# A change to a kernel

A Trainium2 kernel in raw Bass. Each change is traced through the code before it is run; then its result is given, and at the end why.

## The inputs

From the reference program:

~~~python
D_MODEL = 1024
BATCH = 1
SEQ = 256
DEPTH = 2
N_MIXERS = 2
N_MLSTM_LAYERS = (DEPTH + N_MIXERS - 1) // N_MIXERS
N_ATTN_LAYERS = DEPTH // N_MIXERS
MLSTM_HEADS = 4
MLSTM_QK_DIM = D_MODEL // (2 * MLSTM_HEADS)
MLSTM_V_DIM = D_MODEL // MLSTM_HEADS
MLSTM_CHUNK = 128
MLSTM_N_GATES = 4 * MLSTM_HEADS
MLSTM_IN_WIDTH = 2 * MLSTM_HEADS * MLSTM_QK_DIM + 2 * D_MODEL + MLSTM_N_GATES
FGATE_BIAS_LO = 3.0
FGATE_BIAS_HI = 6.0
ATTN_HEAD_DIM = 64
ATTN_Q_HEADS = D_MODEL // ATTN_HEAD_DIM
ATTN_KV_HEADS = 4
ATTN_GROUP = ATTN_Q_HEADS // ATTN_KV_HEADS
WINDOW = 128
ATTN_BLOCK = 128
ATTN_IN_WIDTH = (ATTN_Q_HEADS + 2 * ATTN_KV_HEADS) * ATTN_HEAD_DIM
ROPE_THETA = 10000.0
D_FF = -(-(8 * D_MODEL) // (3 * 256)) * 256
EPS = 1e-6
DEPTH_2 = 1
N_META = 16
BLOCK_Q = 128
RMS_EPS = 1e-6
MLA_HEADS = 16
MLA_Q_RANK = 256
MLA_KV_RANK = 128
MLA_NOPE_DIM = 64
MLA_ROPE_DIM = 32
MLA_V_DIM = 64
MLA_WIDTH = MLA_HEADS * MLA_V_DIM
FOX_HEADS = 16
FOX_HEAD_DIM = 64
def setup_inputs(seed=0):
    out = dict(first_inputs(seed))
    for name, value in second_inputs(seed + 1).items():
        if name != "x":
            out[name + "_2"] = value
    return out
def setup_inputs(seed=0):
    import zlib
    import numpy as np
    out = dict(_drawn_inputs(seed))
    spreads = {}
    factors = {'mlstm_norm_w': 3.129, 'attn_sink': 40.634, 'norm_ffn_w': 3.12}
    for name, (base, spread) in spreads.items():
        noise = np.random.default_rng([zlib.crc32(name.encode()), seed]).standard_normal(out[name].shape)
        drawn = base * np.exp(spread * noise) if base else spread * noise
        out[name] = __import__('jax').numpy.asarray(drawn.astype(out[name].dtype))
    for name, factor in factors.items():
        out[name] = (out[name] * factor).astype(out[name].dtype)
    return out
~~~

## The kernel

This version passes the check below. Parts that the changes do not touch are left out, as marked.

~~~python
from contextlib import ExitStack
import numpy as np
import concourse.bass as bass
from concourse import mybir
from concourse.alu_op_type import AluOpType as ALU
F32 = mybir.dt.float32
F32R = mybir.dt.float32r
I32 = mybir.dt.int32
ACT = mybir.ActivationFunctionType
AX = mybir.AxisListType.X
P = 128
R = 2
S = P * R
M = 16
L = M + S
D = 1024
KT = D // P
CH = 512
EPS = 1e-6
# ... lines 20 to 22 left out
HD = 64
NH = 16
# ... lines 25 to 27 left out
C_FFN = (8, 24)
C_AKV, C_AQ, C_AOUT = 19, 20, 22
C_C0, C_FK, C_FQ, C_FV, C_ZM, C_GA, C_BRM, C_ZF, C_GB, C_BRF, C_OUT = 35, 36, 38, 40, 42, 43, 46, 48, 49, 52, 54
N_CHUNKS = 56
STRIDE = {"zm": 2, "ga": 2, "zf": 3, "gb": 1}
U_GATES, U_DOWN, U_K, U_V, U_Q = 0, (1, 23), 45, 46, 47
# ... lines 34 to 47 left out
NG = 4
# ... lines 49 to 52 left out
RIDERS = [[("fk", b), ("fk", b + 1)] for b in range(FK_EARLY, 8, 2)]
# ... lines 54 to 60 left out
TAIL_KEYS = [("brf", c, r) for c in range(2) for r in range(R)]
GROUP = 8
GROUP_ENDS = {GROUP: 0, 2 * GROUP: 1, 3 * GROUP: 2, 2 * NH - 1: 3}
FOX_PAIRS = range(NH - 1, 2 * NH - 1, 2)
def acc_plan():
    keys = [("mq", i) for i in range(2)]
    keys += [(n, c, r) for n in ("mv", "mo", "mout") for c in range(2) for r in range(R)]
    keys += [("ffn0", f, r) for f in range(FB) for r in range(R)]
    keys += [("av",), ("ak",)] + [("aq", j) for j in range(NG)]
    keys += [("aout", c, r) for c in range(2) for r in range(R)]
    keys += [("ffn1", f, r) for f in range(FB) for r in range(R)]
    keys += [("c0", t) for t in range(3)] + [("fk", b) for b in range(FK_EARLY)]
    keys += [("uk", p) for p in range(8) if p % 4 < 2] + [("uv", t, c) for t in range(3) for c in range(2)]
    keys += [("uq", 0)]
    keys += [("uq", 1), ("uq", 2)]
    for n in range(2 * NH):
        keys += RIDERS[n]
    keys += TAIL_KEYS + [("out", c, r) for c in range(2) for r in range(R)]
    assert len(set(keys)) == len(keys)
    return {k: n for n, k in enumerate(keys)}
USE = acc_plan()
OUT_PARTS = ((0, slice(0, D)), (1, slice(0, CH)), (1, slice(CH, D)))
A_HALVES = {0: (C_AOUT, 0), 4: (C_AOUT, 1), 7: (C_AOUT + 1, 0)}
ST_TILES = {"m_out": 8, "f0": 8, "x1": 8, "a_out": 8, "f1": 8, "u": 8, "cqkv": 3, "o_mla": 8, "o_fox": 8, "mixed": 8}
LAST = {("fk", 3): C_FK, ("fk", 7): C_FK + 1, ("fq", 3): C_FQ, ("fq", 7): C_FQ + 1}
for _name, _c in (("mv", C_MV), ("mout", C_MOUT), ("aout", C_AOUT), ("zm", C_ZM), ("brm", C_BRM),
                  ("ga", C_GA), ("zf", C_ZF), ("brf", C_BRF), ("gb", C_GB), ("out", C_OUT)):
    for _j in range(2):
        LAST[(_name, _j, 1)] = _c + _j * STRIDE.get(_name, 1)
for _j in range(2):
# ... lines 91 to 93 left out
for _n, _keys in enumerate(RIDERS):
    if LAST.get(_keys[-1], N_CHUNKS) + 2 < N_CHUNKS and _n + 1 < 2 * NH:
        _c = LAST[_keys[-1]] + 2
        _at = _n + (len(_keys) == 2)
        HALVES.setdefault(_at, []).append((_c, 0))
        HALVES.setdefault(_at + (_c != C_FK + 3), []).append((_c, 1))
ZN = {k: i for i, k in enumerate([("zm", c, r) for c in range(2) for r in range(R)] + [("zf", c, r) for c in range(2) for r in range(R)])}
def z_count(i):
    return i + 1 + (4 if i >= 4 else 0)
ST = {}
_at = 0
for _name, _n in ST_TILES.items():
# ... lines 106 to 112 stand in the diff
        def sb(name, shape, dt=F32):
            return ctx.enter_context(nc.sbuf_tensor(name, shape, dt))
        def sem(name):
            return ctx.enter_context(nc.semaphore(name))
        bank = [ctx.enter_context(nc.psum_tensor(f"bank{i}", [P, 512], F32)) for i in range(8)]
        acc, tp = bank[0:2], bank[2:4]
        sc_bank, as_bank = (bank[4], bank[3]), (bank[2], bank[3], bank[4], bank[6])
        def tp_bank(n):
            return bank[2] if ST["o_mla"] <= n < ST["o_fox"] + FOX_EARLY else tp[n % 2]
        w_raw = sb("w_raw", [P, 2, 4, CH])
        w_hi = sb("w_hi", [P, 2, KT, CH], F32R)
        w_lo = sb("w_lo", [P, 2, KT, CH], F32R)
        s_raw = sb("s_raw", [P, 2, D])
        s_hi = sb("s_hi", [P, 2, D], F32R)
        s_lo = sb("s_lo", [P, 2, D], F32R)
        h = sb("h", [P, R, D])
# ... lines 129 to 134 left out
        stat = sb("stat", [P, 32])
# ... lines 136 to 138 left out
        def ar(off, *shape):
            n = int(np.prod(shape))
            v = arena[:, off:off + n]
            names = "abcd"[:len(shape)]
            if len(shape) == 1:
                return v
            return v.rearrange(f"p ({' '.join(names)}) -> p {' '.join(names)}", **dict(zip(names[1:], shape[1:])))
# ... lines 146 to 155 left out
        XN = ar(4224, R, D)
        xt = ar(0, KT, S)
        mqT, mkT, m_kn = ar(0, H0, S), ar(1024, H0, S), ar(2048, R, H0, DK)
        v_aug, o_gate = ar(6272, R, H0, VW), ar(8336, R, D)
# ... lines 160 to 175 left out
        cosT, sinT, a_o = ar(14720, S), ar(14976, S), ar(6272, R, D)
# ... lines 177 to 179 left out
        pos_i = ar(11648, S).bitcast(I32)
        a_sm, a_pt = (ar(4224, NG, R, S), ar(9344, NG, R, S)), ar(15744, 2, 4, P)
        fkT, fqT, f_v, f_vm = ar(0, 8, L), ar(2176, 8, S), s_raw[:, :, :], ar(6272, D)
        kT, v_m, v_mm = ar(7296, NH, L), ar(11648, R, D), ar(13696, D)
        o_fox, y_mix = ar(7296, R, D), ar(9344, R, D)
        q_h, sm, pt = ar(14720, 2, S), ar(15232, 2, 416), ar(16064, 640)
        meta_p = [ar(off, R, GROUP * M) for off in (5760, 6016, 14720, 14976)]
        vu_rows, vf_rows = ar(1088, D)[0:M, :], [ar(4736, CH)[32 * c:32 * c + M, :] for c in range(2)]
        meta_v = [v_mm[:, 0:CH], v_mm[:, CH:D], f_vm[:, 0:CH], f_vm[:, CH:D]]
        root_p = stat[:, 8:24].rearrange("p (r a) -> p r a", r=R)
        b2c, b2k = ar(16704, L + S), ar(15232, L + P)
        c_mask, q_tab, k_tab, k_sum = b2c[:, 0:L], b2c[:, L:], b2k[:, 0:L], b2k[:, L:]
        cn, cqn = ar(11648, 3, KC0), ar(11648 + 3 * KC0, 3, 384)
        out_sq = ar(11648, CH)
        fv_rest, META_G = ffn_nat[:, :, :, :].rearrange("p a r n -> p (a r n)")[:, 0:CH], 5
        g_last = lambda t, n: t[:, 2 * L:2 * L + 3 * M * n].rearrange("p (k t) -> p k t", k=n)
# ... lines 196 to 201 stand in the diff
        o_mla = XN
        ffn_flat = ffn_nat[:, :, :, :].rearrange("p a r n -> p (a r n)")
        ncum = ffn_flat[0:NH, 512:512 + L]
        cum_hl, cum_sel = g_hi[:, 0:L], g_lo[:, 0:NH]
        r_row = ffn_nat[:, :, :, :].rearrange("p a r n -> p (a r n)")[:, 0:L]
        z_t = ffn_nat[:, :, :, :].rearrange("p a r n -> p a (r n)")
        row_g = ar(6272, D)
        x_landed, w_first = [sem("x_landed0"), sem("x_landed1")], sem("w_first")
        q_hi_ok, q_lo_ok, r0_ok, r0_ps, gates_ps, mk_ps, mk_ok = (
            sem(n) for n in ("q_hi_ok", "q_lo_ok", "r0_ok", "r0_ps", "gates_ps", "mk_ps", "mk_ok"))
        par_landed, xt_landed = sem("par_landed"), [sem("xt_landed0"), sem("xt_landed1")]
        xt_hi, xt_lo = sem("xt_hi"), sem("xt_lo")
        w_landed = [sem("w_landed0"), sem("w_landed1")]
        w_hi_ok, w_lo_ok = sem("w_hi_ok"), sem("w_lo_ok")
        s_landed = [sem("s_landed0"), sem("s_landed1")]
        s_hi_ok, s_lo_ok, s_used = sem("s_hi_ok"), sem("s_lo_ok"), sem("s_used")
        acc_ready = [sem("acc_ready0"), sem("acc_ready1")]
        acc_free = [sem("acc_free0"), sem("acc_free1")]
        tp_ready, st_hi_ok, st_lo_ok = sem("tp_ready"), sem("st_hi_ok"), sem("st_lo_ok")
        xn_ready = sem("xn_ready")
        h_ready, h_half = sem("h_ready"), sem("h_half")
        av_ok = sem("av_ok")
        um_ok, um_ps, um_g, um_hi, um_lo, ru_ok, ru_ps, rrow_ok = (
# ... lines 225 to 231 stand in the diff
        silu_ok, g_tp, g_hi_ok, g_lo_ok = sem("silu_ok"), sem("g_tp"), sem("g_hi_ok"), sem("g_lo_ok")
        one_ok = sem("one_ok")
        out_landed = sem("out_landed")
        def landed(i):
            return 16 * (i + 1)
        block = ctx.enter_context(nc.Block())
        gr_ok, fa_ok, fe_ok, rows_ok, hl_ok, mc_ps, mc_ok = (sem(n) for n in ("gr_ok", "fa_ok", "fe_ok", "rows_ok", "hl_ok", "mc_ps", "mc_ok"))
        kn_ps, kn_ok, bc_ps, t_ok, in_ps, ei_ok = (sem(n) for n in ("kn_ps", "kn_ok", "bc_ps", "t_ok", "in_ps", "ei_ok"))
        s0_ps, wt_ok, sd_ok, kw_ok, c_ps, c_ok, qi_ok = (sem(n) for n in ("s0_ps", "wt_ok", "sd_ok", "kw_ok", "c_ps", "c_ok", "qi_ok"))
        n_ps, rd_ok, hf_ok, n_done, hs_ok, va_ok = (sem(n) for n in ("n_ps", "rd_ok", "hf_ok", "n_done", "hs_ok", "va_ok"))
        og1_ok = sem("og1_ok")
        n_bank = (bank[6], bank[7], bank[4], bank[6])
        c_bank = (bank[5], bank[7])
        ang_ok, tab_ok, rot_ok, es_in, es_ok = (sem(n) for n in ("ang_ok", "tab_ok", "rot_ok", "es_in", "es_ok"))
        sc_ps, nm_ok, p_ok, pt_ps, pt_ok, ptm_ok, o_ps, o_ok = (
            sem(n) for n in ("sc_ps", "nm_ok", "p_ok", "pt_ps", "pt_ok", "ptm_ok", "o_ps", "o_ok"))
        k_ok, cum_ok = sem("k_ok"), sem("cum_ok")
        f_ps, f1_ok, f2_ok, ncum_ok, kpe_ps, kp_ok, kr_ps = (
            sem(n) for n in ("f_ps", "f1_ok", "f2_ok", "ncum_ok", "kpe_ps", "kp_ok", "kr_ps"))
        th_ok, z_ok, meta_part, xm_ok = sem("th_ok"), sem("z_ok"), sem("meta_part"), sem("xm_ok")
        vm_ok, uk_ps, uk_act, uk_dve = sem("vm_ok"), sem("uk_ps"), sem("uk_act"), sem("uk_dve")
        mp_ok, og_ps, og_ok, hx_ok, vu_ok = sem("mp_ok"), sem("og_ps"), sem("og_ok"), sem("hx_ok"), sem("vu_ok")
        uq_ps, uq_ok = sem("uq_ps"), sem("uq_ok")
        mt_ps, mt_ok = sem("mt_ps"), sem("mt_ok")
        blank_ok, um_landed, fm_landed = sem("blank_ok"), sem("um_landed"), [sem("fm_landed0"), sem("fm_landed1")]
# ... lines 257 to 259 left out
        def _(sp):
# ... lines 261 to 306 left out
            out_rows = out_d.rearrange("(r p) d -> p r d", p=P)
            for i, (r, part) in enumerate(OUT_PARTS):
                sp.wait_ge(z_ok, Z_GATED + i + 1)
                sp.dma_start(out_rows[:, r, part], XN[:, r, part]).then_inc(out_landed, 16)
            sp.wait_ge(out_landed, 16 * len(OUT_PARTS))
        @block.gpsimd
        def _(pool):
            pool.memset(stat[:, :], 1.0).then_inc(one_ok, 1)
# ... lines 315 to 322 left out
            for hh in range(H0):
# ... lines 324 to 339 left out
                pool.wait_ge(acc_free[n % 2], n // 2 + 1)
                og = o_gate[:, hh % 2, hh // 2 * CH:(hh // 2 + 1) * CH]
                pool.tensor_scalar(og, og, 1.0, None, ALU.add).then_inc(og1_ok, 1)
# ... lines 343 to 349 left out
            pool.dma_start(row_g, rows[0]).then_inc(rowg_landed[0], 16)
            pool.wait_ge(hg_ok, R)
            pool.memset(f_vm, 0.0).then_inc(blank_ok, 1)
            pool.wait_ge(tp_ready, ST["cqkv"] + ST_TILES["cqkv"])
# ... lines 354 to 366 left out
            pool.dma_start(row_g, rows[1]).then_inc(rowg_landed[1], 16)
        @block.tensor
        def _(pe):
# ... lines 370 to 373 left out
            def acc_wait(key):
                n = USE[key]
                if n >= 2:
                    pe.wait_ge(acc_free[n % 2], n // 2)
                return acc[n % 2]
            def done(ins, key):
                ins.then_inc(acc_ready[USE[key] % 2], 1)
            def tok_cols(t):
                return slice(0, P) if t == 2 else slice(M + t * P, M + (t + 1) * P)
            def part_a(c, key, t, k0, k1, sh=x_hi, sl=x_lo, n0=0, n1=CH, moved=0):
                bank_ = acc_wait(key) if k0 == 0 else acc[USE[key] % 2]
                cols = tok_cols(t)
                if moved:
                    cols = slice(cols.start - moved, cols.stop - moved)
                for k in range(k0, k1):
                    if k % 4 == 0:
                        pe.wait_ge(w_lo_ok, 2 * c + k // 4 + 1)
                    ins = mm3(bank_[:, 0:n1 - n0], sh[:, k, cols], sl[:, k, cols],
                              w_hi[:, c % 2, k, n0:n1], w_lo[:, c % 2, k, n0:n1], k == 0, k == KT - 1)
                if k1 == KT:
                    done(ins, key)
            def part_meta(c, key, k0, k1):
                bank_ = acc_wait(key) if k0 == 0 else acc[USE[key] % 2]
# ... lines 397 to 404 left out
            def part_b(c, key, b, t0, k0=0, k1=KT):
                bank_ = acc_wait(key) if k0 == 0 else acc[USE[key] % 2]
# ... lines 407 to 413 left out
            def evacuated(*keys):
                for key in keys:
                    pe.wait_ge(acc_free[USE[key] % 2], USE[key] // 2 + 1)
            def to_stationary(name, src, sem_, value, meta=None, ks=None):
# ... lines 418 to 453 left out
            def halves_tile(c, key, b0, k, to=None):
                bank_ = to
                if to is None:
                    bank_ = acc_wait(key) if k == 0 else acc[USE[key] % 2]
# ... lines 458 to 582 left out
            def ffn(layer, mixer, next_st):
                name, c0, u0 = f"ffn{layer}", C_FFN[layer], U_DOWN[layer]
                n0 = USE[(name, 0, 0)]
                def up(f, j, transposes):
                    slot = (c0 + j) % 2
                    for r in range(R):
                        b_ = (n0 + r) % 2
                        pe.wait_ge(acc_free[b_], (n0 + r) // 2 + f)
                        for k in range(KT):
# ... lines 592 to 595 left out
                            cols = tok_cols(r)
# ... lines 597 to 599 left out
                def turn(f):
                    for r in range(R):
                        pe.wait_ge(acc_free[(n0 + r) % 2], (n0 + r) // 2 + f + 1)
# ... lines 603 to 618 left out
                def last_down(f):
                    pe.wait_ge(g_lo_ok, FB * layer + f + 1)
                    for cc in range(2):
                        cols = slice(cc * CH, (cc + 1) * CH)
# ... lines 623 to 635 left out
                def first(k, r):
                    if k % 4 == 0:
                        pe.wait_ge(w_lo_ok, 2 * c0 + k // 4 + 1)
                    cols = tok_cols(r)
                    ins = mm3(acc[(n0 + r) % 2][:, :], x_hi[:, k, cols], x_lo[:, k, cols],
                              w_hi[:, c0 % 2, k, :], w_lo[:, c0 % 2, k, :], k == 0, k == KT - 1)
                    if k == KT - 1:
                        ins.then_inc(acc_ready[(n0 + r) % 2], 1)
                pe.wait_ge(acc_free[n0 % 2], n0 // 2)
                for k in range(KT - 2):
# ... lines 646 to 649 left out
                    for r in range(R):
                        if (k, r) == (0, 1):
                            pe.wait_ge(acc_free[(n0 + 1) % 2], (n0 + 1) // 2)
# ... lines 653 to 674 left out
            def a_value_tiles(k):
                bank_ = acc_wait(("av",)) if k == 0 else acc[USE[("av",)] % 2]
# ... lines 677 to 686 left out
            streamed("x1", residual_rows, {4: lambda: pe.wait_ge(h_ready, 2)},
# ... lines 688 to 794 left out
            def cqkv_turn(*ks):
                to_stationary("cqkv", lambda r, k: cqn[:, 1 + r, k * P:(k + 1) * P], xn_ready, 4,
                              meta=lambda k: cqn[0:M, 0, k * P:(k + 1) * P], ks=ks)
# ... lines 798 to 801 left out
            st_wait("cqkv")
# ... lines 803 to 871 left out
            def values(n, v):
# ... lines 873 to 876 left out
                at = slice(n % GROUP * HD, (n % GROUP + 1) * HD)
# ... lines 878 to 880 left out
            def meta_turn(g):
# ... lines 882 to 884 left out
                pe.wait_ge(st_lo_ok, (ST["o_mla"], ST["o_mla"] + 4, ST["o_mla"] + 8, ST["o_fox"] + FOX_EARLY)[g])
# ... lines 886 to 894 left out
            def rider(key, half):
                kind = key[0]
                if kind in ("fk", "fq"):
                    b = key[1]
                    c = (C_FK if kind == "fk" else C_FQ) + b // 4
                    part_b(c, key, b % 4, 0 if kind == "fk" else M)
                    return
                c = {"fv": C_FV, "zm": C_ZM, "brm": C_BRM, "ga": C_GA, "zf": C_ZF, "brf": C_BRF, "gb": C_GB,
                     "out": C_OUT}[kind] + key[1] * STRIDE.get(kind, 1)
                if kind == "fv" and key[2] == 0:
                    pe.wait_ge(xm_ok, 1)
                    part_meta(c, key, 4 * half, 4 * half + 4)
                    return
                t = key[2] - 1 if kind == "fv" else key[2]
                y = kind in ("brm", "brf")
                part_a(c, key, t, 4 * half, 4 * half + 4, sh=y_hi if y else x_hi, sl=y_lo if y else x_lo,
                       moved=M if y else 0)
# ... lines 912 to 922 left out
            def head_values(n):
                cols = slice(n % NH * HD, (n % NH + 1) * HD)
# ... lines 925 to 979 left out
            def y_tiles(name, src, ready, c, keys, st_hi, st_lo, moved, first):
                for k in range(KT):
                    st_wait(name, k)
                    if first <= k + 2 < KT:
                        if k + 2 in ready:
                            pe.wait_ge(z_ok, ready[k + 2])
                        to_stationary(name, src, None, 0, ks=(k + 2,))
                    for key in keys:
                        part_a(c, key, key[2], k, k + 1, sh=st_hi, sl=st_lo, moved=moved)
            def o_fox_rows(r, k):
                return o_fox[:, r, k * P:(k + 1) * P]
            def mixed_rows(r, k):
                return y_mix[:, r, k * P:(k + 1) * P]
            y_tiles("o_fox", o_fox_rows, {FOX_EARLY: 12}, C_BRF, [("brf", 0, r) for r in range(R)], y_hi, y_lo, M, FOX_EARLY)
            for half in range(2):
                rider(("brf", 1, 0), half)
            to_stationary("mixed", mixed_rows, z_ok, 14, ks=range(2))
            for half in range(2):
                rider(("brf", 1, 1), half)
            y_tiles("mixed", mixed_rows, {4: 16}, C_OUT, [("out", 0, r) for r in range(R)], x_hi, x_lo, 0, 2)
            for r in range(R):
                for half in range(2):
                    rider(("out", 1, r), half)
        @block.scalar
        def _(act):
            def split_main(c, slot):
                for g in range(2):
                    act.wait_ge(w_landed[g], 16 * c + 16)
                    act.activation(w_hi[:, slot, 4 * g:4 * g + 4, :], w_raw[:, g, :, :], ACT.Copy).then_inc(w_hi_ok, 1)
            def split_side(u, after=None):
                act.wait_ge(s_landed[u % 2], 16 * (u // 2 + 1))
                if after is not None:
                    act.wait_ge(acc_ready[USE[after] % 2], USE[after] // 2 + 1)
                act.activation(s_hi[:, u % 2, :], s_raw[:, u % 2, :], ACT.Copy).then_inc(s_hi_ok, 1)
            def acc_in(key):
                n = USE[key]
                act.wait_ge(acc_ready[n % 2], n // 2 + 1)
                return acc[n % 2]
            def freed(ins, key):
                ins.then_inc(acc_free[USE[key] % 2], 1)
                if key in LAST and [key] not in RIDERS and LAST[key] + 2 < N_CHUNKS:
                    split_main(LAST[key] + 2, LAST[key] % 2)
            def carry(out, key, width=CH, scale=1.0, rows=P):
                b = acc_in(key)
                freed(act.activation(out, b[0:rows, 0:width], ACT.Copy, scale=scale), key)
            def meta_in(out, rest, key, width):
                b = acc_in(key)
                act.activation(rest, b[2 * M:3 * M, 0:width], ACT.Copy)
                act.activation(out, b[0:M, 0:width], ACT.Copy).then_inc(acc_free[USE[key] % 2], 1)
                act.drain().then_inc(meta_part, 1)
            def split_st(name, hi, scale=None, a=M, ks=None, after=None):
                for k in range(ST_TILES[name]) if ks is None else ks:
# ... lines 1032 to 1035 left out
                    sc = 1.0 if scale is None else scale(k)
                    act.activation(hi(k), tp_bank(n)[:, a:L], ACT.Copy, scale=sc).then_inc(st_hi_ok, 1)
            def sums(name, src, after, value, scratch=XN):
                act.wait_ge(after, value)
                for r in range(R):
                    ins = act.activation(scratch[:, r, :], src[:, r, :], ACT.Square, accum_out=stat[:, r:r + 1])
                ins.then_inc(ss_ok, 1)
            def x_tile(t, a=M):
                return lambda k: t[:, k, a:L]
            def split_both(name, scale, c, slot, first=0, hi=None):
                for k in range(KT):
                    if k >= first:
                        split_st(name, hi or x_tile(x_hi), scale, ks=(k,))
# ... lines 1049 to 1056 left out
            act.activation(stat[:, 30:31], stat[:, 30:31], ACT.Square)
            act.wait_ge(par_landed, 16)
            for k in range(KT):
                if k in (0, 2):
                    act.wait_ge(xt_landed[k // 2], 16)
                act.activation(x_hi[:, k, M:L], xt[:, k, :], ACT.Copy, scale=pcol("norm_mix0", k)).then_inc(xt_hi, 1)
# ... lines 1063 to 1069 left out
                if k in (5, 6):
# ... lines 1071 to 1073 left out
                    if r:
                        ins.then_inc(ss_ok, 1)
# ... lines 1076 to 1087 left out
            act.activation(row_b[0:H0, :, :], row_b[0:H0, :, :], ACT.Ln, bias=1.0).then_inc(fe_ok, 1)
# ... lines 1089 to 1091 left out
            for c in range(2):
                for r in range(R):
# ... lines 1094 to 1097 left out
                    else:
                        key = ("mv", c, r)
                        act.activation(v_aug[:, r, 2 * c:2 * c + 2, 0:DV], acc_in(key)[:, :], ACT.Copy,
                                       scale=stat[:, 24 + r:25 + r]).then_inc(acc_free[USE[key] % 2], 1)
# ... lines 1102 to 1104 left out
            def squares(hh):
                act.wait_ge(n_done, 2 * hh + 2)
                for r in range(R):
                    ins = act.activation(m_sq[:, 4 * r + hh, :], XN[:, r, hh * DV:(hh + 1) * DV], ACT.Square,
                                         accum_out=stat[:, 4 * (hh // 2) + 2 * r + hh % 2:4 * (hh // 2) + 2 * r + hh % 2 + 1])
                if hh % 2:
                    ins.then_inc(ss_ok, 1)
            def gate_in_0(hh):
                key = ("mo", hh // 2, hh % 2)
                b = acc_in(key)
                freed(act.activation(o_gate[:, hh % 2, hh // 2 * CH:(hh // 2 + 1) * CH], b[:, :], ACT.Tanh,
                                     scale=half_0[:, hh % 2:hh % 2 + 1]), key)
            m2_tile = lambda k: y_hi[:, k, :]
            for hh in range(H0):
# ... lines 1119 to 1138 left out
                for r in range(R):
                    n = 4 * hh + 2 * r
                    act.wait_ge(rd_ok, 2 * hh + r + 1)
                    act.activation(XN[:, r, hh * DV:(hh + 1) * DV], n_bank[2 * r][:, 0:DV], ACT.Copy,
                                   scale=small[:, 2:3]).then_inc(hf_ok, 1)
# ... lines 1144 to 1147 left out
            def mixer_out(name, c, ffn_st, gain):
# ... lines 1149 to 1162 left out
                act.wait_ge(h_ready, 1 if ffn_st == "f0" else 3)
                square(0)
                tile(3)
                square(1).then_inc(ss_ok, 1)
# ... lines 1167 to 1174 left out
            def ffn(layer, after):
                c0, u0, n0 = C_FFN[layer], U_DOWN[layer], USE[(f"ffn{layer}", 0, 0)]
                def gate(f):
                    for r in range(R):
                        act.wait_ge(acc_ready[(n0 + r) % 2], (n0 + r) // 2 + f + 1)
                        act.activation(ffn_nat[:, 0, r, :], acc[(n0 + r) % 2][:, 0:256], ACT.Silu,
                                       scale=stat[:, 24 + r:25 + r]).then_inc(silu_ok, 1)
# ... lines 1182 to 1207 left out
                if layer == 0:
                    act.wait_ge(meta_landed, 16)
                    act.activation(um[0:M, :], hm[0:M, :], ACT.Square, accum_out=stat[0:M, 0:1]).then_inc(ss_ok, 1)
# ... lines 1211 to 1228 left out
            def x1():
                split_st("x1", x_tile(x_hi), lambda k: pcol("norm_mix1", k))
# ... lines 1231 to 1236 left out
            def exps(n, tiles, s0):
                act.wait_ge(nm_ok, n + 1)
                for r in range(R):
                    ins = act.activation(tiles(r), tiles(r), ACT.Exp, bias=small[:, s0 + 2 + r:s0 + 3 + r],
                                         accum_out=small[:, s0 + 4 + r:s0 + 5 + r])
                ins.then_inc(p_ok, 1)
            def a_exps(n):
# ... lines 1244 to 1246 left out
                for r in range(R):
                    t = a_sm[j % 2][:, g, r, :]
                    ins = act.activation(t, t, ACT.Exp, bias=st_[:, 1, r * NG + g:r * NG + g + 1],
                                         accum_out=st_[:, 2, r * NG + g:r * NG + g + 1])
# ... lines 1251 to 1274 left out
            def u_():
# ... lines 1276 to 1283 left out
                square(h[:, 1, :], 1).then_inc(ss_ok, 1)
# ... lines 1285 to 1290 left out
                square(XN[:, 1, :], 3).then_inc(ss_ok, 1)
# ... lines 1292 to 1301 left out
            ins.then_inc(ss_ok, 1)
# ... lines 1303 to 1308 left out
            split_st("cqkv", x_tile(cst_h, 0), lambda k: pcol("q_norm", k), a=0)
# ... lines 1310 to 1338 left out
            def forget_logs():
# ... lines 1340 to 1342 left out
                act.activation(f_row[0:NH, 2, :], f_row[0:NH, 2, :], ACT.Ln, bias=1.0).then_inc(f2_ok, 1)
            def gate_in(key):
                b = acc_in(key)
                if key in ZN:
                    i = ZN[key]
                    if i >= 2:
                        act.wait_ge(z_ok, z_count(i - 2))
                    act.activation(z_t[:, i % 2, :], b[:, :], ACT.Tanh,
                                   scale=half_u[:, key[2]:key[2] + 1]).then_inc(th_ok, 1)
# ... lines 1352 to 1355 left out
                freed(act.activation(out[:, key[2], key[1] * CH:(key[1] + 1) * CH], b[:, :], ACT.Tanh,
                                     scale=half_u[:, key[2]:key[2] + 1]), key)
# ... lines 1358 to 1360 left out
            def rider(key):
                kind = key[0]
                if kind in ("fk", "fq"):
                    if key in LAST:
                        acc_in(key)
                elif kind == "fv":
                    if key[1:] == (0, 0):
                        act.wait_ge(s_lo_ok, N_UNITS)
                    cols = slice(key[1] * CH, (key[1] + 1) * CH)
                    if key[2] == 0:
                        meta_in(vf_rows[key[1]], fv_rest[32 * key[1]:32 * key[1] + M, :], key, CH)
                    else:
                        carry(f_v[:, key[2] - 1, cols], key, scale=scale_u[:, key[2] - 1:key[2]])
                elif kind in ("brm", "brf"):
                    if key in LAST and LAST[key] + 2 < N_CHUNKS:
                        acc_in(key)
                        if [key] not in RIDERS:
                            split_main(LAST[key] + 2, LAST[key] % 2)
                elif kind == "out":
                    carry(o_fox[:, key[2], key[1] * CH:(key[1] + 1) * CH], key)
                else:
                    gate_in(key)
# ... lines 1383 to 1385 left out
            def head_exps(n):
# ... lines 1387 to 1392 left out
                at = slice(n % GROUP * M, (n % GROUP + 1) * M)
                act.activation(meta_p[n // GROUP][:, :, at], kept, ACT.Copy).then_inc(mp_ok, 1)
            head_exps(0)
            head_exps(1)
            for n in range(2 * NH):
                keys = RIDERS[n]
                if n in FOX_PAIRS:
                    head_exps(n + 1)
                if len(keys) == 2:
                    rider(keys[0])
# ... lines 1403 to 1406 left out
                if n in FOX_TURNS:
                    split_st("o_fox", lambda k: y_hi[:, k, :], ks=FOX_TURNS[n])
# ... lines 1409 to 1412 left out
                if keys:
                    rider(keys[-1])
# ... lines 1415 to 1417 left out
                    split_side(U_Q + 2 + n // 4)
                if n == LOGS_AT:
                    forget_logs()
            for g in range(2):
                split_half(C_BRF + 1, (C_BRF + 1) % 2, g)
            split_st("o_fox", lambda k: y_hi[:, k, :], ks=range(4, KT))
            for i, key in enumerate(TAIL_KEYS):
                if i == len(TAIL_KEYS) - 1:
                    split_st("mixed", x_tile(x_hi), lambda k: 0.5, ks=(0, 1))
# ... lines 1427 to 1441 stand in the diff
                for g in range(2):
                    dve.wait_ge(w_hi_ok, 2 * c + g + 1)
                    dve.tensor_tensor(w_lo[:, slot, 4 * g:4 * g + 4, :], w_raw[:, g, :, :],
                                      w_hi[:, slot, 4 * g:4 * g + 4, :], ALU.subtract).then_inc(w_lo_ok, 1)
            def rest_side(u):
                dve.wait_ge(s_hi_ok, u + 1)
                dve.tensor_tensor(s_lo[:, u % 2, :], s_raw[:, u % 2, :], s_hi[:, u % 2, :], ALU.subtract).then_inc(s_lo_ok, 1)
            def after_key(key):
                if key in LAST and [key] not in RIDERS and LAST[key] + 2 < N_CHUNKS:
                    rest_main(LAST[key] + 2, LAST[key] % 2)
            def acc_in(key):
                n = USE[key]
                dve.wait_ge(acc_ready[n % 2], n // 2 + 1)
                return acc[n % 2]
            def rest_st(name, hi, lo, scale=None, a=M, ks=None):
                for k in range(ST_TILES[name]) if ks is None else ks:
                    n = ST[name] + k
                    dve.wait_ge(st_hi_ok, n + 1)
                    src = tp_bank(n)[:, a:L]
                    if scale is None:
                        ins = dve.tensor_tensor(lo(k), src, hi(k), ALU.subtract)
                    else:
                        ins = dve.scalar_tensor_tensor(out=lo(k), in0=src, scalar=scale(k), in1=hi(k),
                                                       op0=ALU.mult, op1=ALU.subtract)
                    ins.then_inc(st_lo_ok, 1)
            def rstd_steps(name, parts, rows=P, first=0, out=24):
                i, n = RMS[name], sum(w for w, _ in parts)
                dve.wait_ge(ss_ok, i + 1)
                at = 0
                for w, width in parts:
                    dve.tensor_scalar(stat[0:rows, 8 + at:8 + at + w], stat[0:rows, first + at:first + at + w], 1.0 / width, EPS, ALU.mult, ALU.add)
                    at += w
                x, y, t = stat[0:rows, 8:8 + n], stat[0:rows, 16:16 + n], stat[0:rows, first:first + n]
                dve.drain()
                dve.tensor_scalar(y.bitcast(I32), x.bitcast(I32), -0.5, float(0x5F3759DF), ALU.mult, ALU.add)
                dve.tensor_scalar(x, x, -0.5, None, ALU.mult)
                for step in range(3):
# ... lines 1479 to 1484 left out
                    dve.scalar_tensor_tensor(out=y if step < 2 else stat[0:rows, out:out + n], in0=t, scalar=1.5, in1=y,
                                             op0=ALU.add, op1=ALU.mult)
# ... lines 1487 to 1490 left out
            def root_col(k):
                return stat[:, 24 + k:25 + k]
# ... lines 1493 to 1497 left out
            def rest_both(name, scale, c, slot, first=0, second=True, hi=None, lo=None):
# ... lines 1499 to 1534 left out
            def scaled_pair(out, b, scale, sem_):
# ... lines 1536 to 1621 left out
            for hh in range(H0):
# ... lines 1623 to 1645 left out
                for r in range(R):
                    for d in range(2):
# ... lines 1648 to 1657 left out
                        if d == 0:
                            dve.reciprocal(small[:, 2:3], small[:, 1:2]).then_inc(rd_ok, 1)
                        else:
# ... lines 1661 to 1666 left out
                            dve.scalar_tensor_tensor(out=xs, in0=b[:, 0:DV], scalar=small[:, 3:4], in1=xs,
                                                     op0=ALU.mult, op1=ALU.add).then_inc(n_done, 1)
            steps = rstd_steps("hs23", [(4, DV)], first=4)
# ... lines 1670 to 1678 left out
            def mixer_out(name, ch, ffn_st, gain):
                for c in range(2):
                    for r in range(R):
# ... lines 1682 to 1686 left out
                        dve.tensor_tensor(hs, hs, b[:, :], ALU.add).then_inc(acc_free[USE[key] % 2], 1)
# ... lines 1688 to 1734 left out
            def meta_rows():
                rstd("meta", [(1, D)], rows=M, out=28)
                dve.tensor_scalar(um[0:M, :], hm[0:M, :], stat[0:M, 28:29], None, ALU.mult).then_inc(um_ok, 1)
            def ffn(layer, first_tiles, after):
                c0, u0, n0 = C_FFN[layer], U_DOWN[layer], USE[(f"ffn{layer}", 0, 0)]
                def product(f, between=None):
                    for r in range(R):
# ... lines 1742 to 1745 left out
                        dve.scalar_tensor_tensor(out=ffn_nat[:, 1, r, :], in0=acc[b_][:, 256:512], scalar=root_col(r),
                                                 in1=ffn_nat[:, 0, r, :], op0=ALU.mult, op1=ALU.mult).then_inc(acc_free[b_], 1)
# ... lines 1748 to 1791 left out
            def rotated(key, out):
# ... lines 1793 to 1796 left out
                dve.tensor_tensor(a_sin, both, sin2, ALU.mult).then_inc(acc_free[USE[key] % 2], 1)
# ... lines 1798 to 1802 left out
                rest_st("x1", x_tile(x_hi), x_tile(x_lo), lambda k: pcol("norm_mix1", k), ks=ks)
            def x1():
# ... lines 1805 to 1817 left out
                dve.wait_ge(acc_free[n % 2], n // 2 + 1)
# ... lines 1819 to 1846 left out
            def group_masked(j):
# ... lines 1848 to 1861 left out
                dve.tensor_tensor(st_[:, 3, :].rearrange("p (r g) -> p r g", r=R), st_[:, 1, :].rearrange("p (r g) -> p r g", r=R),
                                  sinks, ALU.add).then_inc(es_in, 1)
# ... lines 1864 to 1902 left out
            def u_():
                u_tiles((2, 3))
                dve.wait_ge(rowg_landed[0], 16)
                for r in range(R):
                    dve.tensor_tensor(XN[:, r, :], h[:, r, :], row_g, ALU.mult).then_inc(hg_ok, 1)
# ... lines 1908 to 1914 left out
                dve.wait_ge(ss_ok, RMS["u"] + 1)
# ... lines 1916 to 1928 left out
            def keys_scaled(b):
                bk = acc_in(("fk", b))
                dve.tensor_tensor(fkT[:, b, :], bk[:, 0:L], r_row, ALU.mult).then_inc(acc_free[USE[("fk", b)] % 2], 1)
            def queries_scaled(b):
                bk = acc_in(("fq", b))
                dve.scalar_tensor_tensor(out=fqT[:, b, :], in0=bk[:, 0:S], scalar=HD ** -0.5, in1=r_row[:, M:L],
                                         op0=ALU.mult, op1=ALU.mult).then_inc(acc_free[USE[("fq", b)] % 2], 1)
# ... lines 1936 to 1947 left out
            rest_st("cqkv", x_tile(cst_h, 0), x_tile(cst_l, 0), lambda k: pcol("q_norm", k), a=0)
# ... lines 1949 to 1954 left out
            for p in range(1, 8, 2):
# ... lines 1956 to 1962 left out
                ins.then_inc(acc_free[USE[("uk", p)] % 2] if p % 4 < 2 else uk_dve, 1)
# ... lines 1964 to 1989 left out
            def gate(key):
                if key[0] == "fv" and key[2] == 0:
                    v = vf_rows[key[1]]
                    dve.wait_ge(meta_part, key[1] + 1)
                    dve.tensor_tensor(v, v, fv_rest[32 * key[1]:32 * key[1] + M, :], ALU.add).then_inc(vm_ok, 1)
# ... lines 1995 to 1997 left out
                cols = slice(c * CH, (c + 1) * CH)
                if key in ZN:
# ... lines 2000 to 2003 left out
                    dve.scalar_tensor_tensor(out=t, in0=t, scalar=1.0, in1=z[:, :], op0=ALU.add,
                                             op1=ALU.mult).then_inc(acc_free[USE[key] % 2], 1)
                    if key[:2] != ("zf", 1):
                        dve.drain()
                        dve.scalar_tensor_tensor(out=out, in0=t, scalar=half_u[:, r:r + 1], in1=out, op0=ALU.mult,
                                                 op1=ALU.mult).then_inc(z_ok, 1)
# ... lines 2010 to 2013 left out
                dve.wait_ge(acc_free[USE[gate_key] % 2], USE[gate_key] // 2 + 1)
                ins = dve.scalar_tensor_tensor(out=g, in0=g, scalar=1.0, in1=b[:, :], op0=ALU.add, op1=ALU.mult)
                ins.then_inc(acc_free[USE[key] % 2], 1)
                if key[0] == "brm":
                    dve.drain().then_inc(z_ok, 1)
                else:
                    dve.drain()
                    dve.tensor_tensor(y, y, g, ALU.add).then_inc(z_ok, 1)
# ... lines 2022 to 2033 left out
            def group_out(g):
# ... lines 2035 to 2039 left out
                cols = slice(g % 2 * CH, (g % 2 + 1) * CH)
# ... lines 2041 to 2052 left out
            for r in range(R):
                ins = dve.tensor_scalar(h[:, r, :], XN[:, r, :], fin_u[:, r:r + 1], None, ALU.mult)
            ins.then_inc(hx_ok, 1)
            head_masked(1)
            for n in range(2 * NH):
                keys = RIDERS[n]
# ... lines 2059 to 2069 left out
                if len(keys) == 2:
                    take[keys[0][0]](keys[0][1])
# ... lines 2072 to 2080 left out
                if n in FOX_TURNS:
                    turned = [("o_fox", k) for k in FOX_TURNS[n]]
# ... lines 2083 to 2089 left out
                if len(keys) == 2:
                    take[keys[1][0]](keys[1][1])
                elif keys:
                    gate(keys[-1])
                    after_key(keys[-1])
# ... lines 2095 to 2100 left out
            for r in range(R):
                out = o_fox[:, r, CH:D]
                dve.scalar_tensor_tensor(out=out, in0=z_t[:, r, :], scalar=half_u[:, r:r + 1], in1=out, op0=ALU.mult,
                                         op1=ALU.mult).then_inc(z_ok, 1)
            rest_half(C_BRF + 1, (C_BRF + 1) % 2, 0)
            rest_st("o_fox", lambda k: y_hi[:, k, :], lambda k: y_lo[:, k, :], ks=range(4, KT))
            rest_half(C_BRF + 1, (C_BRF + 1) % 2, 1)
            for i, key in enumerate(TAIL_KEYS):
                if i == len(TAIL_KEYS) - 1:
                    rest_st("mixed", x_tile(x_hi), x_tile(x_lo), lambda k: 0.5, ks=(0, 1))
                gate(key)
# ... lines 2112 to 2129 stand in the diff
                for r in range(R):
                    if c == 0:
# ... lines 2132 to 2142 stand in the diff
                                                     in1=h[:, r, part], op0=ALU.mult, op1=ALU.add).then_inc(z_ok, 1)
def k_tiles(w):
    return w.reshape(-1, P, w.shape[1]).transpose(1, 0, 2)
def main_chunks(i):
    def cols(w, idx=None):
        w = w if idx is None else w[:, idx]
        n = w.shape[1]
        for a in range(0, n, CH):
            part = w[:, a:a + CH]
            if part.shape[1] < CH:
                part = np.concatenate([part, np.zeros((D, CH - part.shape[1]), part.dtype)], 1)
            yield part
    parts = [*cols(i["mlstm_w_in"][0][:, 0:3072]), *cols(i["mlstm_w_out"][0])]
    ff = 2816
# ... lines 2157 to 2163 left out
    def rope_halves(heads, at):
        return np.concatenate([at + hd * HD + e * hf + np.arange(hf) for e in range(2) for hd in heads])
    parts += cols(aw, np.concatenate([rope_halves(range(NG), 1024), np.arange(1280, 1536)]))
    parts += cols(aw, np.concatenate([rope_halves(HEADS[NG * j:NG * (j + 1)], 0) for j in range(NG)]))
    parts += cols(i["attn_w_out"][0][np.concatenate([np.arange(hd * HD, (hd + 1) * HD) for hd in HEADS])])
# ... lines 2169 to 2174 left out
    parts += cols(np.concatenate([cq, ckv, kpe, kpe[:, swap], fl], 1))
# ... lines 2176 to 2178 left out
    for m in (fk, fq, fv, *turns(zm, ga), i["w_br_mla_2"][0], *zfs, *gbs, i["w_br_fox_2"][0], i["w_out_2"][0]):
        parts += cols(m)
# ... lines 2181 to 2183 left out
def side_units(i):
    g = i["mlstm_w_in"][0][:, 3072:]
    gates = np.zeros((D, P), g.dtype)
    for q in range(4):
        gates[:, 32 * q:32 * q + H0] = g[:, q * H0:(q + 1) * H0]
    units = [k_tiles(gates).reshape(P, D)]
    for j in range(2):
        units += list(i["ffn_w_out"][j].reshape(2 * FB, P, D))
    kv = i["w_ukv_2"][0].reshape(P, NH, 2, HD)
    units += [kv[:, :, 0].reshape(P, D), kv[:, :, 1].reshape(P, D)]
# ... lines 2194 to 2197 left out
    for j in range(4):
        units.append(k_tiles(q[:, 4 * j:4 * j + 4].reshape(256, CH)).reshape(P, D))
    return np.stack(units)
def param_tile(i):
    t = np.zeros((P, N_PC), np.float32)
    def put(name, v):
        t[:v.shape[0], PC[name]:PC[name] + v.shape[1]] = v
# ... lines 2205 to 2257 left out
~~~

## The check

Each version is built for the chip and then run in the instruction-level simulator with its race detector on. The run must end, and the outputs must be finite and agree with the reference within bounds. A version can fail by a data race, a semaphore race, a deadlock, NaN or inf, wrong values, a read of memory that it has not written, or a refusal by the build. The simulator fills memory that was never written with NaN and refuses most reads of bytes that still belong to an earlier tile.

## Change 1, to the kernel above

~~~diff
--- before.py
+++ after.py
@@ -106,7 +106,7 @@
     ST[_name] = _at
     _at += _n
 Z_GATED = 16
-RMS = {n: i for i, n in enumerate(("x0", "hs01", "hs23", "f0", "meta", "x1", "f1", "fin", "u", "cqkv", "post0", "post1"))}
+RMS = {n: i for i, n in enumerate(("x0", "hs01", "hs23", "f0", "meta", "x1", "f1", "fin", "u", "cqkv", "half0", "half1", "post0", "post1"))}
 def two_blocks(nc, w_main, w_side, params, rows, c_l0, c_l1, c_b2, ident_d, x_d, x_t, meta_d, pos_d, out_d):
     ctx = ExitStack()
     with ctx:
@@ -196,6 +196,7 @@
         meta_hi, meta_lo = g_last(g_hi, META_G), g_last(g_lo, KT - META_G)
         hm, um, m_tmp = ar(11904, D), ar(12928, D), ar(3328, KT, M)
         sq = ar(9840, D)
+        half_mean, neg_half, root_len = stat[:, 8:10], stat[:, 10:12], stat[:, 12:14]
         gain_u, scale_u, half_u, fin_u = pcol("norm_mix0", 0, KT), small[:, 32:34], small[:, 34:36], small[:, 36:38]
         kp, f_row = ar(2560, L), ar(2832, 4, L)
         last_gh, last_gl, last_sh, last_sl = x_hi[:, 2:4, M:L], x_lo[:, 2:4, M:L], x_hi[:, 4:8, M:L], x_lo[:, 4:8, M:L]
@@ -225,7 +226,7 @@
             sem(n) for n in ("um_ok", "um_ps", "um_g", "um_hi", "um_lo", "ru_ok", "ru_ps", "rrow_ok"))
         hg_ok = sem("hg_ok")
         rs_ok, rb_ps = sem("rs_ok"), sem("rb_ps")
-        ss_ok = sem("ss_ok")
+        ss_ok, half_ok = sem("ss_ok"), sem("half_ok")
         in_landed, meta_landed, c0_landed, c1_landed, c2_landed = (
             sem("in_landed"), sem("meta_landed"), sem("c0_landed"), sem("c1_landed"), sem("c2_landed"))
         pos_landed, rowg_landed = sem("pos_landed"), [sem("rowg_landed0"), sem("rowg_landed1")]
@@ -1427,15 +1428,19 @@
                 rider(key)
             acc_in(TAIL_KEYS[-1])
             split_both("mixed", lambda k: 0.5, C_OUT + 1, (C_OUT + 1) % 2, first=2)
+            act.activation(stat[:, 30:31], stat[:, 30:31], ACT.Sqrt, scale=0.0)
             for c in range(2):
                 for r in range(R):
+                    sums = stat[:, 2 + 2 * r + c:3 + 2 * r + c]
                     if c == 0:
                         rider(("out", c, r))
                     act.drain()
-                    ins = act.activation(out_sq, acc_in(("out", c, r))[:, :] if c else o_fox[:, r, 0:CH], ACT.Square,
-                                         accum_out=stat[:, 2 + 2 * r + c:3 + 2 * r + c])
+                    ins = act.activation(out_sq, acc_in(("out", c, r))[:, :] if c else o_fox[:, r, 0:CH], ACT.Square, accum_out=sums)
                     if c == 1:
-                        ins.then_inc(ss_ok, 1)
+                        act.wait_ge(half_ok, r + 1)
+                        act.drain()
+                        ins = act.activation(root_len[:, r:r + 1], sums, ACT.Sqrt, scale=1.0 / D, bias=half_mean[:, r:r + 1])
+                    ins.then_inc(ss_ok, 1)
         @block.vector
         def _(dve):
             def rest_main(c, slot):
@@ -2112,18 +2117,14 @@
                 after_key(key)
             rest_both("mixed", lambda k: 0.5, C_OUT + 1, (C_OUT + 1) % 2, first=2)
             dve.wait_ge(rowg_landed[1], 16)
-            def row_root(between):
-                x, y, t = stat[:, 8:9], stat[:, 16:17], stat[:, 0:1]
-                dve.tensor_scalar(x, t, 1.0 / D, EPS, ALU.mult, ALU.add)
-                dve.drain()
-                dve.tensor_scalar(y.bitcast(I32), x.bitcast(I32), -0.5, float(0x5F3759DF), ALU.mult, ALU.add)
-                dve.tensor_scalar(x, x, -0.5, None, ALU.mult)
-                between()
-                for step in range(3):
-                    dve.drain()
-                    dve.scalar_tensor_tensor(out=t, in0=y, scalar=y, in1=x, op0=ALU.mult, op1=ALU.mult)
-                    dve.drain()
-                    dve.scalar_tensor_tensor(out=y if step < 2 else root_col(0), in0=t, scalar=1.5, in1=y, op0=ALU.add, op1=ALU.mult)
+            def row_root(r):
+                x, y, t = stat[:, 14:15], stat[:, 16:17], stat[:, 17:18]
+                dve.tensor_scalar(x, stat[:, 3 + 2 * r:4 + 2 * r], -0.5 / D, neg_half[:, r:r + 1], ALU.mult, ALU.add)
+                dve.reciprocal(y, root_len[:, r:r + 1])
+                dve.drain()
+                dve.scalar_tensor_tensor(out=t, in0=y, scalar=y, in1=x, op0=ALU.mult, op1=ALU.mult)
+                dve.drain()
+                dve.scalar_tensor_tensor(out=root_col(0), in0=t, scalar=1.5, in1=y, op0=ALU.add, op1=ALU.mult)
                 dve.drain()
             for c in range(2):
                 half = slice(c * CH, (c + 1) * CH)
@@ -2132,11 +2133,14 @@
                         n = USE[("out", c, r)]
                         dve.wait_ge(acc_free[n % 2], n // 2 + 1)
                         dve.tensor_tensor(XN[:, r, half], o_fox[:, r, half], row_g[:, half], ALU.mult)
+                        dve.wait_ge(ss_ok, RMS[f"half{r}"] + 1)
+                        dve.tensor_scalar(half_mean[:, r:r + 1], stat[:, 2 + 2 * r:3 + 2 * r], 1.0 / D, EPS, ALU.mult, ALU.add)
+                        dve.drain()
+                        dve.tensor_scalar(neg_half[:, r:r + 1], half_mean[:, r:r + 1], -0.5, None, ALU.mult).then_inc(half_ok, 1)
                         continue
+                    dve.tensor_tensor(XN[:, r, half], acc_in(("out", c, r))[:, :], row_g[:, half], ALU.mult)
                     dve.wait_ge(ss_ok, RMS[f"post{r}"] + 1)
-                    dve.tensor_tensor(stat[:, 0:1], stat[:, 2 + 2 * r:3 + 2 * r], stat[:, 3 + 2 * r:4 + 2 * r], ALU.add)
-                    dve.drain()
-                    row_root(lambda: dve.tensor_tensor(XN[:, r, half], acc[USE[("out", c, r)] % 2][:, :], row_g[:, half], ALU.mult))
+                    row_root(r)
                     for rr, part in OUT_PARTS:
                         if rr == r:
                             dve.scalar_tensor_tensor(out=XN[:, r, part], in0=XN[:, r, part], scalar=root_col(0),
~~~

### Trace

1. The hunks, in the diff's order.
 - `RMS` gains "half0" and "half1" before "post0"; indices become half0=10, half1=11, post0=12, post1=13.
 - New views of `stat`: `half_mean` columns 8-9, `neg_half` 10-11, `root_len` 12-13.
 - A new semaphore, `half_ok`.
 - ScalarE tail: a Sqrt on `stat[:, 30:31]`, a local `sums`, a `ss_ok` increment on all four trips, and for c=1 a `half_ok` wait, a drain and a Sqrt into `root_len`.
 - VectorE `row_root(r)`: rewritten with a reciprocal and one Newton step on columns 14, 16 and 17.
 - VectorE tail loop: c=0 now waits on `ss_ok` and writes `half_mean` and `neg_half`; c=1 multiplies out of the accumulator bank before its `ss_ok` wait.

2. `ss_ok` counts. "cqkv" keeps index 9, so the count is 10 when the tail starts, as the old post0 wait of 11 requires. ScalarE then increments on (c,r) = (0,0), (0,1), (1,0), (1,1), giving 11, 12, 13, 14. VectorE waits for `RMS["half0"] + 1` = 11, half1 12, post0 13, post1 14, in that order. One engine does these increments in program order. The counts agree.

3. Can the two engines wait on each other? ScalarE at (1,0) needs `half_ok` 1, which VectorE gives at (0,0) after `ss_ok` 11, already reached by ScalarE at (0,0). At (1,1) it needs 2, given at VectorE's (0,1) after `ss_ok` 12. Both come before any VectorE wait for 13. No cycle exists.

4. Does the name `sums` break the earlier helper `def sums(name, src, ...)`? Both bind in the same Python function, so the helper is overwritten on the first tail trip. Nothing printed after that trip calls it, and earlier calls have already been built.

5. `stat` columns, first trip. ScalarE's Square writes column 2 through `accum_out` and increments; VectorE waits for 11, then writes column 8 as `stat[:, 2:3]` × 1/D + EPS. The `dve.drain()` that follows precedes the read of column 8 into column 10, and `half_ok` rides on that second instruction. So when ScalarE passes `act.wait_ge(half_ok, r + 1)`, column 8 is complete. At r=1 the columns are 4, 9 and 11.

6. ScalarE's (1,0): Square writes column 3, then `act.drain()` stands before the Sqrt that reads it. Bias is column 8, scale 1/1024, output column 12. A per-partition bias with an immediate scale is a legal ACTIVATE form. The `ss_ok` increment is on the Sqrt, and the drain before it also covers column 3, which VectorE reads next. At (1,1) the columns are 5, 9 and 13.

7. Could the new columns collide with `root_p`, columns 8-23? Its uses lie in omitted lines, so they cannot be traced. In the printed tail the former `row_root` already wrote columns 8 and 16 at about this point. VectorE writes columns 8-11; ScalarE writes 12-13 only after a `half_ok` from VectorE's tail, hence behind VectorE's earlier work. Nothing printed contradicts this use.

8. `row_root(0)`: x = -0.5/D × column 3 + column 10 is -0.5 times the mean square plus EPS, and y is the reciprocal of column 12, the square root of that same quantity. Both write different columns, and a drain follows. Then t = y·y·x, drain, (t + 1.5)·y: a correct reciprocal-root Newton step. Is `neg_half[1]` settled before `row_root(1)` reads it? The drains inside `row_root(0)` lie between. Values look right and finite.

9. The preload Sqrt has scale 0.0 on column 30, which `pool.memset(stat[:, :], 1.0)` filled and ScalarE rewrote with Square. It gives sqrt(0) and adds no access by another engine in the printed code.

10. Now the moved read. The removed block was entered only after `dve.wait_ge(ss_ok, RMS[f"post{r}"] + 1)`; its `between()` then read `acc[USE[("out", c, r)] % 2]`. Thus ScalarE's Square of that bank had finished before VectorE opened it. The new order is `dve.tensor_tensor(XN[:, r, half], acc_in(("out", c, r))[:, :], row_g[:, half], ALU.mult)` first and the `ss_ok` wait afterwards.

11. What orders the two reads for (1,0)? ScalarE calls `acc_in(("out", 1, 0))`, which waits for `acc_ready[n % 2]` ≥ n // 2 + 1, and runs Square over all 128 partitions and 512 columns. VectorE's `acc_in` waits for the same semaphore at the same value and reads the same 2 KiB bank, all quadrants. TensorE's one increment releases both.

12. Does an earlier handshake separate them by chance? VectorE reaches (1,0) after its second `half_ok`, which followed `ss_ok` 12, ScalarE's Square at (0,1). ScalarE's Square at (1,0) comes after (0,1) and a drain, and before its own `half_ok` wait. So the `half_ok` wait orders VectorE's c=0 work before the Sqrt, not VectorE's c=1 read against the Square. The next common point is `ss_ok` 13, behind both reads. The pair is unordered.

13. Are two reads harmless? The Trainium skill's PSUM page says two engines on one bank and quadrant at once raise `PSUM_COLLISION`, reads against reads included, and that colliding readers mostly get wrong data. For c=0 the code still avoids this: ScalarE squares the SBUF copy `o_fox`, and VectorE multiplies that copy too, after `acc_free`.

14. At (1,1) the other accumulator bank is involved, with the same two `acc_in` waits. VectorE arrives after `row_root(0)` and the output scaling, with no wait on ScalarE's second Square. That pair is unordered as well.

15. Weighing: counts, arithmetic, column hand-offs and operands hold up. The fault met first is the (1,0) bank shared by ScalarE's Square and VectorE's multiply, both released by one `acc_ready`. It follows from the dropped order, whatever the timing. The forecast is a PSUM bank conflict reported by the race detector; the remaining doubt is whether the detector counts two reads.

Verdict before the run: it fails with a data race (chance of passing: 19 in 100).

### Result

The version failed with a data race.

~~~text
PsumBankConflict: PSUM bank conflict (core 0): Activation READ(bank0) and the earlier DVE READ(bank0) both use PSUM bank 0, partitions 0-31, and nothing orders them: the earlier instruction is DVE instruction #1052 and engine Activation is only synchronized with DVE instructions through #1045.
Prior Instruction I-8611 : DVE TensorTensor wait:S[acc_ready0]>=67 out=[dt.float32@arena_set+4736:[[17232, 128], [1, 512]]] in=[dt.float32@bank0_set:[[512, 128], [1, 512]], dt.float32@arena_set+6784:[[17232, 128], [1, 512]]] op=AluOpType.mult 
Current Instruction I-6667 : ACT Activation wait:S[acc_ready0]>=67 out=[dt.float32@arena_set+11648:[[17232, 128], [1, 512]], dt.float32@stat_set+3:[[32, 128], [1, 1]]] in=[dt.float32@bank0_set:[[512, 128], [1, 512]], 0, 1, 0] func=ActivationFunctionType.Square 
~~~

## Trying a fix

Steps 10 to 13 found it: I-8611 is VectorE's multiply, I-6667 ScalarE's Square, both released by `acc_ready0` at 67 on bank0. Step 14 covers bank1. The multiply must wait for the Square alone; `acc_free` can say so and keep the multiply ahead of `ss_ok`.

~~~diff
--- before.py
+++ after.py
@@ -1438,4 +1438,5 @@
                     ins = act.activation(out_sq, acc_in(("out", c, r))[:, :] if c else o_fox[:, r, 0:CH], ACT.Square, accum_out=sums)
                     if c == 1:
+                        ins.then_inc(acc_free[USE[("out", c, r)] % 2], 1)
                         act.wait_ge(half_ok, r + 1)
                         act.drain()
@@ -2139,4 +2140,6 @@
                         dve.tensor_scalar(neg_half[:, r:r + 1], half_mean[:, r:r + 1], -0.5, None, ALU.mult).then_inc(half_ok, 1)
                         continue
+                    n = USE[("out", c, r)]
+                    dve.wait_ge(acc_free[n % 2], n // 2 + 1)
                     dve.tensor_tensor(XN[:, r, half], acc_in(("out", c, r))[:, :], row_g[:, half], ALU.mult)
                     dve.wait_ge(ss_ok, RMS[f"post{r}"] + 1)
~~~

Each c=1 Square now raises its bank's `acc_free` to n // 2 + 1, and the multiply waits for that, so both banks are covered. TensorE needs no later release, and ScalarE signals before its `half_ok` wait, so no cycle arises. `ss_ok` counts stay. The remaining risks are an `acc_free` total changed in left-out lines and a hidden clash on `stat` columns 9 to 17; both look small. Chance of passing: 88 in 100.

The patched version passed the check.

The run confirms that the added order closes the reported pair and brings no new fault; it was not made on a chip. The patch cures the fault: each c = 1 Square ends before the multiply of its bank, and the multiply may still run beside the Sqrt. What it gives up is the overlap of those two reads. It mends row 1 as well, though no run tested that trip alone.

## Why change 1 failed

Two engines may not use one bank and quadrant at once, reads against reads included, as the Trainium skill's PSUM page states. Before the change, ScalarE's Square itself raised `ss_ok`, and the multiply ran in `row_root` after that wait. A run on the chip could be harmed: the page measures `PSUM_COLLISION` and wrong data for overlapping reads. Harm requires overlap, which the shared release allows.

The trace in hindsight. Steps 10 to 13 decided the case, and the message confirms the pair of trip (1,0). The failing run settles the doubt in step 15: the detector does count two reads. The message does not name step 14's pair, (1,1); the patched version orders it in the same way. The `ss_ok` values 11 to 14 of step 2 and the `stat` columns 3 and 5 of step 6 hold. Step 7 rested on left-out lines for `root_p`, and the passing run reported no clash there.

To carry over. When a PSUM read is moved above a semaphore wait, check whether that wait was all that kept it apart from another engine's access, read or write, to the same bank and quadrant; a shared "ready" semaphore releases both readers and orders neither.
